# A change to a kernel

A Trainium2 kernel in Tile. Each change is traced through the code before it is run; then its result is given, and at the end why.

## The inputs

From the reference program:

~~~python
D_MODEL = 1024
BATCH = 1
SEQ = 256
DEPTH = 2
N_HEADS = 16
HEAD_DIM = D_MODEL // N_HEADS
N_KV_GROUPS = 4
HEADS_PER_GROUP = N_HEADS // N_KV_GROUPS
N_BRANCH = 3
CMP_LEN = 32
CMP_STRIDE = 16
CMP_HIDDEN = 4 * HEAD_DIM
SLC_LEN = 64
SLC_TOP_N = 16
WINDOW = 512
Q_BLOCK = 64
D_FF = 2816
CONV_WIDTH = 3
RMS_EPS = 1e-6
NEG_INF = -1e30
FORCE_SCORE = 1e30
kernel_name = "yoco_shortconv_nsa_macaron_trunk"
_drawn_inputs = setup_inputs
def setup_inputs(seed: int = 0) -> dict:
    key = jax.random.key(seed)
    ks = jax.random.split(key, 20)
    f32 = jnp.float32
    D = D_MODEL
    n_a = DEPTH // 2
    n_b = DEPTH - n_a
    kv_cols = N_BRANCH * 2 * N_KV_GROUPS * HEAD_DIM
    def dense(k, shape, fan_in):
        return jax.random.normal(k, shape, f32) * fan_in ** -0.5
    def small(k, shape, s):
        return jax.random.normal(k, shape, f32) * s
    return {
        "x": jax.random.normal(ks[0], (BATCH, SEQ, D), f32),
        "c": jax.random.normal(ks[1], (BATCH, D), f32),
        "ada_w": dense(ks[2], (DEPTH, D, 9 * D), D),
        "ada_b": small(ks[3], (DEPTH, 9 * D), 0.01),
        "norm_g": 1.0 + small(ks[4], (DEPTH, 3, 2, D), 0.05),
        "ffn_w_in": dense(ks[5], (DEPTH, 2, D, 2 * D_FF), D),
        "ffn_w_out": dense(ks[6], (DEPTH, 2, D_FF, D), D_FF),
        "a_w_in": dense(ks[7], (n_a, D, 3 * D), D),
        "a_conv": dense(ks[8], (n_a, CONV_WIDTH, D), CONV_WIDTH),
        "a_w_out": dense(ks[9], (n_a, D, D), D),
        "kv_norm_g": 1.0 + small(ks[10], (D,), 0.05),
        "kv_ada_w": dense(ks[11], (D, 2 * D), D),
        "kv_ada_b": small(ks[12], (2 * D,), 0.01),
        "kv_w": dense(ks[13], (D, kv_cols), D),
        "cmp_pos": small(ks[14], (2, CMP_LEN, HEAD_DIM), 0.1),
        "cmp_w1": dense(ks[15], (2, CMP_LEN * HEAD_DIM, CMP_HIDDEN), CMP_LEN * HEAD_DIM),
        "cmp_w2": dense(ks[16], (2, CMP_HIDDEN, HEAD_DIM), CMP_HIDDEN),
        "b_w_in": dense(ks[17], (n_b, D, N_HEADS * HEAD_DIM + N_BRANCH * N_HEADS), D),
        "b_w_out": dense(ks[18], (n_b, N_HEADS * HEAD_DIM, D), N_HEADS * HEAD_DIM),
    }
def setup_inputs(seed=0):
    import zlib
    import numpy as np
    out = dict(_drawn_inputs(seed))
    spreads = {}
    factors = {'ada_b': 2.838, 'kv_norm_g': 3.079, 'kv_ada_b': 8.0, 'cmp_pos': 9.158}
    for name, (base, spread) in spreads.items():
        noise = np.random.default_rng([zlib.crc32(name.encode()), seed]).standard_normal(out[name].shape)
        drawn = base * np.exp(spread * noise) if base else spread * noise
        out[name] = jnp.asarray(drawn.astype(out[name].dtype))
    for name, factor in factors.items():
        out[name] = (out[name] * factor).astype(out[name].dtype)
    return out
~~~

## The kernel

This version passes the check below. Parts that the changes do not touch are left out, as marked.

~~~python
from contextlib import ExitStack
import numpy as np
import concourse.bass as bass
import concourse.tile as tile
from concourse import mybir
from concourse._compat import with_exitstack
F32 = mybir.dt.float32
F32R = mybir.dt.float32r
AF = mybir.ActivationFunctionType
OP = mybir.AluOpType
AX = mybir.AxisListType
D = 1024
S = 256
KC = 8
FC = 22
NH = 16
EPS = 1e-6
ADA = [(1, 0, 2), (4, 3, 5), (7, 6, 8), (19, 18, None), (10, 9, 11), (13, 12, 14), (16, 15, 17)]
# ... lines 19 to 25 stand in the diff
    G_HEAD = 0.8
    def __init__(self, ctx, tc, aps):
        self.tc, self.nc, self.a = tc, tc.nc, aps
        self.const = ctx.enter_context(tc.tile_pool(name="const", bufs=1))
        self.wp = ctx.enter_context(tc.tile_pool(name="wp", bufs=1))
# ... lines 31 to 43 stand in the diff
        return self.pool
# ... lines 45 to 98 stand in the diff
        self.n_dma = self.n_spl = 0
    def w_dma(self, upto):
        while self.n_dma < min(upto, len(self.plan)):
            src, keys, _, n = self.plan[self.n_dma]
            t = self.wp.tile([128, 2048], F32, name="raw", bufs=self.RAW)
            w = n * max(len(keys), 1)
            self.nc.sync.dma_start(t[:, :w], src)
            self.raw[self.n_dma] = t
            self.n_dma += 1
    def fwd(self, n, g=0.0):
# ... lines 109 to 121 left out
        for i, last, hi, lo, raw in todo:
# ... lines 123 to 152 left out
    def g_dma(self, upto):
        while self.n_gd < min(upto, len(self.g_order)):
            t = self.gp.tile([128, D], F32, name="graw", bufs=self.GEM)
            self.nc.sync.dma_start(t, self.a["ada"][self.n_gd])
            self.g_raw[self.n_gd] = t
            self.n_gd += 1
# ... lines 159 to 191 left out
    def pump(self, rate):
        self.credit += rate
        while self.credit >= 1:
            self.g_step()
            self.credit -= 1
    def bank(self, name="in"):
        return self.ps.tile([128, 512], F32, name=name, bufs=2)
    def mm3(self, out, xh, xl, wh, wl, start, stop):
        mm = self.nc.tensor.matmul
# ... lines 201 to 210 stand in the diff
                self.mm3(o, self.hx[:, k, 0, ts], self.hx[:, k, 1, ts], wh[:, sl], wl[:, sl], k == 0, k == KC - 1)
# ... lines 212 to 228 stand in the diff
        o = self.bank("tr")
        for i in range(n):
            self.nc.tensor.transpose(o[:, i * 128:i * 128 + 128], src[:, i * 128:i * 128 + 128], self.ident)
        return o[:, :n * 128].rearrange("p (n t) -> p n t", n=n)
    def hilo(self, h, src):
        self.nc.scalar.activation(h[0], src, AF.Copy)
        self.nc.vector.tensor_sub(h[1], src, h[0].bitcast(F32))
    def row_of(self, m):
        self.g_need(m)
        for c in range(2):
            o = self.bank("tr")
            for i in range(4):
                self.nc.tensor.transpose(o[:, i * 128:i * 128 + 128],
                                         self.mod[:, m, 4 * c + i:4 * c + i + 1].to_broadcast([128, 128]), self.ident)
            self.nc.scalar.activation(self.G[:, c * 512:c * 512 + 512], o, AF.Copy)
    def squares(self, src, name, c):
        nc = self.nc
# ... lines 246 to 252 stand in the diff
            add(s[:, 2:3], s[:, 0:1], self.eps)
            return None
# ... lines 255 to 320 stand in the diff
        return self.pool.tile([128, 2, 2, S], F32R, name="H", bufs=4)
    def evac_in(self, o):
        nc = self.nc
        sg = self.tmp.tile([128, 256], F32, name="sg")
        ht = self.tmp.tile([128, 256], F32, name="ht", bufs=4)
        nc.scalar.activation(sg, o[:, 0:256], AF.Silu)
        nc.vector.tensor_mul(ht, o[:, 256:512], sg)
        return ht
    def turn_in(self, ht, H, t):
        ts = slice(t * 128, t * 128 + 128)
        o = self.turned(ht, 2)
# ... lines 332 to 392 stand in the diff
            if p < 2:
                cs = self.tmp.tile([128, 256], F32, name="sg")
# ... lines 395 to 404 stand in the diff
                    if t:
                        for i in range(2):
                            k = 4 * q + 2 * p + i
                            y = y1[:, k, :]
                            nc.vector.tensor_scalar(y, v[:, i, 2:], self.cw[:, 2, k:k + 1], None, op0=OP.mult)
                            nc.vector.scalar_tensor_tensor(y, v[:, i, 1:1 + S], self.cw[:, 1, k:k + 1], y,
# ... lines 411 to 456 stand in the diff
        for u in range(2):
            wh, wl = self.unit(*name, u)
            for k in range(4 * u, 4 * u + 4):
                for c in range(2):
                    sl = slice((k % 4 * 2 + c) * 128, (k % 4 * 2 + c) * 128 + 128)
                    hh, hl = self.hx[:, k, 0, :], self.hx[:, k, 1, :]
# ... lines 463 to 533 stand in the diff
            for j in range(8):
                jj = i * 8 + j
# ... lines 536 to 544 stand in the diff
        for e in range(2):
            o = self.bank("tr")[:, :120].rearrange("p (i n) -> p i n", i=2)
            for i in range(2):
                nc.tensor.transpose(o[:, i, :], self.hid[e][:60, i * 128:i * 128 + 128], self.ident[:60, :60])
            t = self.pool.tile([128, 2, 60], F32, name="hT", bufs=2)
            nc.vector.tensor_copy(t, o)
            self.hT.append(t)
    def cmp_keys(self):
        nc = self.nc
        kp = self.bank("tr")[:, :60]
# ... lines 555 to 570 left out
    def cmp_values(self):
        nc = self.nc
        vp = self.bank("tr")[:, :128].rearrange("p (a d) -> p a d", a=2)
        for a in range(2):
            for i in range(2):
                nc.tensor.matmul(vp[:, a, :], self.rep[a][:, i].rearrange("p c n -> p (c n)"), self.w2[:, i, 128:192],
                                 start=a == 0 and i == 0, stop=a == 1 and i == 1, skip_group_check=True)
        for a in range(2):
            nc.vector.tensor_mul(self.BD[:, 4 * a:4 * a + 4].rearrange("p c (h d) -> p (c h) d", h=2),
                                 vp[:, a, None, :].to_broadcast([128, 8, 64]),
                                 self.rmask[:, :, None].to_broadcast([128, 8, 64]))
    def att_pool(self):
        nc = self.nc
# ... lines 584 to 601 stand in the diff
        wh, wl = self.unit("q1", i - 2, u)
        for k in range(4 * u, 4 * u + 4):
            for c in range(2):
                sl = slice((k % 4 * 2 + c) * 128, (k % 4 * 2 + c) * 128 + 128)
                self.mm3(self.qo[:, c, :], wh[:, sl], wl[:, sl], self.hx[:, k, 0, :], self.hx[:, k, 1, :],
# ... lines 607 to 622 left out
        nc.scalar.activation(gv, o, AF.Exp, scale=-1.0)
# ... lines 624 to 653 left out
        self.cp = sf
# ... lines 655 to 658 left out
    def heads(self):
# ... lines 660 to 662 left out
        zb = self.Z.rearrange("p k t -> p (k t)")
        st = {}
# ... lines 665 to 673 stand in the diff
            for br in range(2):
                mm(s0[:, br, :], self.Q[p, c, 0:128], self.KT[p, br, c // 4, 0:128], start=br == 0, stop=br == 1,
                   skip_group_check=True)
            st[i] = (s0, s1)
        p3 = ap.tile([128, 512], F32, name="p3")
        self.small = ap.tile([128, 3, S], F32, name="small")
        def p_of(i):
            if i % 4 < 2:
                p = zb[:, i % 4 * 768:i % 4 * 768 + 768]
                p0, p1 = p[:, 512:], p[:, :512]
            else:
                p0 = self.small[:, i % 2, :]
# ... lines 686 to 749 left out
        done = fin = None
        for i in range(NH):
# ... lines 752 to 771 left out
            if i and i % 2 == 0:
                done = pv(i // 2 - 1)
# ... lines 774 to 777 left out
            if i < 4 or 8 <= i < 10:
                self.fwd(1)
            if i > 3:
                self.pump(self.G_HEAD)
# ... lines 782 to 829 stand in the diff
        self.Z = c.tile([128, 2, D], F32, name="z")
        self.hx = c.tile([128, KC, 2, S], F32R, name="hx")
        self.G = c.tile([128, D], F32, name="g")
        self.sc = self.gp.tile([128, D], F32, name="sc")
        self.mod = c.tile([128, 20, 8], F32, name="mod")
# ... lines 835 to 837 left out
        self.ident = sm[:, 320:448]
        self.r, self.r2 = [None, None], [None, None]
# ... lines 840 to 845 left out
        def first_dma():
            k = len(wf)
            if k % 2 == 0:
                wf.append(self.wp.tile([128, 2048], F32, name="raw", bufs=self.RAW))
            else:
                wf.append(wf[-1])
# ... lines 852 to 858 stand in the diff
        self.kvg = sm[:, 256:264]
        self.cw = sm[:, 264:288].rearrange("p (t k) -> p t k", t=3)
# ... lines 861 to 864 left out
        one = c.tile([128, KC], F32, name="one")
        nc.vector.tensor_scalar(one, self.modb[:, 1, :], 1.0, None, op0=OP.add)
        for t in range(2):
            for h in range(2):
                self.r2[t] = self.squares(self.X[:, t, h * 512:h * 512 + 512], "x%d" % t, h)
# ... lines 870 to 880 stand in the diff
            self.g_step()
            v = self.mod[:, 1, k:k + 1]
            nc.vector.scalar_tensor_tensor(v, v, one[:, k:k + 1], self.ng[:, 0, 0, 0, k:k + 1], op0=OP.add, op1=OP.mult)
            v = self.mod[:, 0, k:k + 1]
            nc.vector.tensor_add(v, v, self.modb[:, 0, k:k + 1])
            if k < 5:
# ... lines 887 to 908 stand in the diff
                self.turn_in(ht[b, t], self.Hs[b], t)()
        return first
    def run(self):
        self.w_init()
# ... lines 913 to 943 stand in the diff
    ca = np.ascontiguousarray
    r["x"] = ca(f["x"][0].reshape(2, 128, D).transpose(1, 0, 2))
    r["c"] = ca(f["c"])
    ada = np.concatenate([f["ada_w"].transpose(0, 2, 1).reshape(18, D, D), f["kv_ada_w"].T.reshape(2, D, D)])
    ada = ada.reshape(20, KC, 128, D)
# ... lines 949 to 958 left out
    def cols512(w, parts):
        v = w.reshape(2, 4, 128, -1).transpose(0, 2, 1, 3)
        return ca(np.stack([np.concatenate([v[..., o:o + n] for o, n in p], -1) for p in parts])).reshape(len(parts), 2, 128, 2048)
    def cols256(w, pairs):
        v = w.reshape(KC, 128, -1).transpose(1, 0, 2)
        return ca(np.stack([np.concatenate([v[:, :, o:o + 128] for o in p], -1) for p in pairs])).reshape(len(pairs), 128, 2048)
# ... lines 965 to 973 left out
    cu = [((D + p * 256, 256), (2 * D + p * 256, 256)) for p in range(4)]
    bb = [((q * 512, 512),) for q in range(2)]
    r["cv"] = cols512(aw, [cu[0], cu[1], bb[0], cu[2], cu[3], bb[1]])
# ... lines 977 to 983 stand in the diff
    heads = [(2 * (c // 4) + h) * 4 + c % 4 for c in range(8) for h in range(2)]
    order = np.concatenate([np.arange(64) + 64 * h for h in heads])
    bw = f["b_w_in"][0]
    r["q0"] = cols512(bw[:, order], [((0, 512),)])[0]
# ... lines 988 to 993 left out
def consts(heads):
    big = 1e32
# ... lines 996 to 1023 left out
~~~

## The check

Each version is built for the chip and then run in the instruction-level simulator with its race detector on. The run must end, and the outputs must be finite and agree with the reference within bounds. A version can fail by a data race, a semaphore race, a deadlock, NaN or inf, wrong values, a read of memory that it has not written, or a refusal by the build. The simulator fills memory that was never written with NaN and refuses most reads of bytes that still belong to an earlier tile. Tile gives a tile its slot at its first write; tiles of one tag take their slots in the order in which the code first writes them, while other ready work may be reordered; a deadlock over slots is found when the kernel is built.

## Change 1, to the kernel above

~~~diff
--- before.py
+++ after.py
@@ -19,7 +19,7 @@
 class Trunk:
     RAW = 3
     UNITS = 6
-    GEM = 4
+    GEM = 3
     G_FFN = (1.2, 1.1, 1.0, 0.35)
     G_CONV = 0.75
     G_KV = 0.5
@@ -31,13 +31,10 @@
         self.tmp = ctx.enter_context(tc.tile_pool(name="tmp", bufs=2))
         self.ps = ctx.enter_context(tc.tile_pool(name="ps", bufs=1, space=bass.MemoryType.PSUM))
         self.gp = ctx.enter_context(tc.tile_pool(name="gp", bufs=1))
-        self.low = ctx.enter_context(ExitStack())
         self.big = ctx.enter_context(ExitStack())
-        self.lower("cp")
         ctx.enter_context(tc.manual_schedule())
-    def lower(self, name):
-        self.low.close()
-        self.pers = self.low.enter_context(self.tc.tile_pool(name=name, bufs=1))
+    def quarter(self):
+        return self.wp.tile([128, 1024], F32, name="quarter", bufs=5)
     def swap(self, name):
         self.big.close()
         self.pool = self.big.enter_context(self.tc.tile_pool(name=name, bufs=1))
@@ -45,54 +42,59 @@
     def w_init(self):
         a = self.a
         p = self.plan = []
-        def wi(n, b, pools="AA"):
-            for h in range(2):
-                p.append((a["wi"][n, b, h], [("wi", n, b, 2 * h + i) for i in range(2)], pools[h], 1024))
         def half(name, src, h, pool="A"):
             p.append((src, [(*name, 2 * h + i) for i in range(2)], pool, 1024))
+        def wi(n, b, h, pool="A"):
+            half(("wi", n, b), a["wi"][n, b, h], h, pool)
         def wo(n, b):
             p.append((a["wo"][n, b], [("wo", n, b, i) for i in range(2)], "B", 1024))
-        def ffn(n, b0):
-            for b in range(b0, 10):
-                half(("wi", n, b + 1), a["wi"][n, b + 1, 0], 0)
-                if b0:
-                    for q in ((0, 1) if b == b0 else (b - 1,)):
-                        wo(n, q)
-                elif b:
-                    wo(n, b - 1)
-                half(("wi", n, b + 1), a["wi"][n, b + 1, 1], 1)
+        def ffn(n, late, pools="AAAB"):
+            if not late:
+                for i in range(4):
+                    wi(n, i // 2, i % 2, pools[i])
+                if n == 1:
+                    wi(n, 2, 0)
+                    wo(n, 0)
+                else:
+                    wo(n, 0)
+                    wi(n, 2, 0)
+                wi(n, 2, 1)
+            for b in range(2, 10):
+                wi(n, b + 1, 0)
+                if late and b == 2:
+                    wo(n, 0)
+                wo(n, b - 1)
+                wi(n, b + 1, 1)
             wo(n, 9)
             wo(n, 10)
-        def cv(j, h):
-            half(("cv", j), a["cv"][j, h], h)
-        wi(0, 2)
-        ffn(0, 2)
-        cv(0, 0), cv(0, 1)
-        for j in range(1, 6):
+        def cv(j, h, pool="A"):
+            half(("cv", j), a["cv"][j, h], h, pool)
+        wi(0, 2, 0), wi(0, 2, 1)
+        ffn(0, True)
+        for j in range(6):
             cv(j, 0)
             if j in (3, 4):
                 half(("ao",), a["ao"][j - 3], j - 3, "B")
-            cv(j, 1)
+            cv(j, 1, "AB"[j == 1])
         half(("ao",), a["ao"][2], 2)
         half(("ao",), a["ao"][3], 3)
-        wi(1, 0, "AB")
-        ffn(1, 0)
+        ffn(1, False, "ABAB")
         for h in range(2):
             half(("vv",), a["vv"][h], h)
-        for i in range(4):
-            half(("kw", i), a["kw"][i], 0)
-        p.extend((a["w1"][i], [], None, 2048) for i in range(4))
-        wi(2, 0)
-        ffn(2, 0)
+        for h in range(2):
+            half(("kk",), a["kk"][h], h, "AB"[h])
+        for i in range(2):
+            half(("kw", i), a["kw"][i], 0, "B")
+        ffn(2, False)
         for h in range(2):
             half(("q0",), a["q0"][h], h)
         p.append((a["bg"], [("bg", 0)], "A", 384))
+        p.extend((a["w1"][i], [], None, 2048) for i in range(4))
         for i in range(2):
             half(("q1", i), a["q1"][i], 0)
         for i in range(4):
             half(("bo",), a["bo"][i], i, "AAAB"[i])
-        wi(3, 0, "BA")
-        ffn(3, 0)
+        ffn(3, False, "BAAB")
         self.units = [(i, u) for i, q in enumerate(p) for u in range(len(q[1]))]
         self.whole = [i for i, q in enumerate(p) if not q[1]]
         self.raw, self.spl = {}, {}
@@ -201,10 +203,10 @@
         mm(out, xh, wh, start=start, stop=False, skip_group_check=True)
         mm(out, xh, wl, start=False, stop=False, skip_group_check=True)
         mm(out, xl, wh, start=False, stop=stop, skip_group_check=True)
-    def prod(self, name, t):
-        o = self.bank()
+    def prod(self, name, t, o=None, us=range(4)):
+        o = o or self.bank()
         ts = slice(t * 128, t * 128 + 128)
-        for u in range(4):
+        for u in us:
             wh, wl = self.unit(*name, u)
             for k in (2 * u, 2 * u + 1):
                 sl = slice(k % 2 * 512, k % 2 * 512 + 512)
@@ -212,17 +214,19 @@
             if t:
                 self.spl.pop((*name, u))
         return o
-    def prod_out(self, t, rows, first, last, free=True):
+    def prod_out(self, t, rows, first, last, each=None):
         ts = slice(t * 128, t * 128 + 128)
         if first:
-            self.y[t] = self.ps.tile([128, D], F32, name="y", bufs=2)
+            self.y[t] = [self.ps.tile([128, 512], F32, name="y", bufs=4) for _ in range(2)]
         un = [self.unit(*key) for _, key in rows]
         for c in range(2):
             sl = slice(c * 512, c * 512 + 512)
             for i, (h, _) in enumerate(rows):
-                self.mm3(self.y[t][:, sl], h[:, 0, ts], h[:, 1, ts], un[i][0][:, sl], un[i][1][:, sl],
+                self.mm3(self.y[t][c], h[:, 0, ts], h[:, 1, ts], un[i][0][:, sl], un[i][1][:, sl],
                          first and i == 0, last and i == len(rows) - 1)
-        if t and free:
+            if each:
+                each(c)
+        if t:
             for _, key in rows:
                 self.spl.pop(key)
     def turned(self, src, n):
@@ -246,7 +250,7 @@
         if c == 0:
             self.st = {**getattr(self, "st", {}), name: self.tmp.tile([128, 4], F32, name="st" + name)}
         s = self.st[name]
-        nc.scalar.activation(self.tmp.tile([128, 512], F32, name="junk"), src, AF.Square, scale=1.0 / 32,
+        nc.scalar.activation(self.tmp.tile([128, 512], F32, name="junk", bufs=1), src, AF.Square, scale=1.0 / 32,
                              accum_out=s[:, c:c + 1])
         add = lambda o, x, y, op=OP.add: nc.gpsimd.tensor_tensor(o, x, y, op=op)
         if c == 0:
@@ -255,66 +259,75 @@
         add(s[:, 3:4], s[:, 2:3], s[:, 1:2])
         add(s[:, 2:3], s[:, 3:4], self.mhalf, OP.pow)
         return s[:, 2:3]
-    def post_y(self, t, c):
+    def mean_y(self, t, c):
+        self.r[t] = self.squares(self.y[t][c], "y%d" % t, c)
+    def gated(self, t, c):
         sl = slice(c * 512, c * 512 + 512)
-        y = self.y[t][:, sl]
-        self.r[t] = self.squares(y, "y%d" % t, c)
-        self.nc.vector.tensor_mul(self.Z[:, t, sl], y, self.G[:, sl])
-    def post_x(self, t, c, sq=True):
+        self.nc.vector.tensor_mul(self.Z[:, t, sl], self.y[t][c], self.G[:, sl])
+    def post_x(self, t, c):
         sl = slice(c * 512, c * 512 + 512)
         x = self.X[:, t, sl]
         self.nc.vector.scalar_tensor_tensor(x, self.Z[:, t, sl], self.r[t], x, op0=OP.mult, op1=OP.add)
-        if sq:
-            self.r2[t] = self.squares(x, "x%d" % t, c)
+    def mean_x(self, t, c):
+        self.r2[t] = self.squares(self.X[:, t, c * 512:c * 512 + 512], "x%d" % t, c)
     def normed(self, t, c):
         sl = slice(c * 512, c * 512 + 512)
         self.nc.vector.tensor_scalar(self.Z[:, t, sl], self.X[:, t, sl], self.r2[t], None, op0=OP.mult)
-    def h_of(self, k, p, ts, ma, mb, n=128):
-        nc = self.nc
-        a, b = self.mod[:, ma, k:k + 1], self.mod[:, mb, k:k + 1]
-        h = self.tmp.tile([128, n], F32, name="h32", bufs=4)
-        hi = self.hx[:, k, 0, ts]
-        if k % 2 or n > 128:
-            nc.scalar.activation(h, p, AF.Identity, bias=b, scale=a)
-            nc.scalar.activation(hi, h, AF.Copy)
-        else:
-            nc.scalar.activation(hi, p, AF.Identity, bias=b, scale=a)
-            nc.vector.tensor_scalar(h, p, a, b, op0=OP.mult, op1=OP.add)
-        nc.vector.tensor_sub(self.hx[:, k, 1, ts], h, hi.bitcast(F32))
-        return h
-    def h_half(self, t, c, ma, mb, between=()):
+    def h_turned(self, t):
+        return [self.turned(self.Z[:, t, c * 512:c * 512 + 512], 4) for c in range(2)]
+    def h_split(self, t, p, ma, mb, between={}):
+        nc = self.nc
         ts = slice(t * 128, t * 128 + 128)
-        o = self.turned(self.Z[:, t, c * 512:c * 512 + 512], 4)
-        def rest():
-            for i in range(4):
-                self.h_of(4 * c + i, o[:, i, :], ts, ma, mb)
-                if i < len(between):
-                    between[i]()
-        return rest
-    def turn_over(self, second, ma, mb, first_in, mid=None):
+        a, b = self.mod[:, ma, :], self.mod[:, mb, :]
+        hi, lo = self.hx[:, :, 0, ts], self.hx[:, :, 1, ts]
+        h = [self.tmp.tile([128, 4, 128], F32, name="h32") for _ in range(2)]
+        for k in range(4):
+            nc.scalar.activation(h[0][:, k, :], p[0][:, k, :], AF.Identity, bias=b[:, k:k + 1], scale=a[:, k:k + 1])
+            nc.scalar.activation(hi[:, k, :], h[0][:, k, :], AF.Copy)
+            if k == 0:
+                nc.vector.tensor_mul(h[1], p[1], a[:, 4:8, None].to_broadcast([128, 4, 128]))
+            nc.vector.tensor_sub(lo[:, k, :], h[0][:, k, :], hi[:, k, :].bitcast(F32))
+            if k == 0:
+                nc.vector.tensor_add(h[1], h[1], b[:, 4:8, None].to_broadcast([128, 4, 128]))
+            if k in between:
+                between[k]()
+        nc.scalar.activation(hi[:, 4:8, :], h[1], AF.Copy)
+        nc.vector.tensor_sub(lo[:, 4:8, :], h[1], hi[:, 4:8, :].bitcast(F32))
+    def turn_over(self, rows, ma, mb, first, mid=None, more=(1, 2)):
         self.g_need(ma)
         self.g_need(mb)
+        def each0(c):
+            if c == 0 and mid:
+                mid()
+            self.mean_y(0, c)
+            self.gated(0, c)
+        def each1(c):
+            if c == 0:
+                for i in range(2):
+                    self.post_x(0, i)
+                    self.mean_x(0, i)
+                self.gated(1, 0)
+                self.mean_y(1, 0)
+        self.prod_out(0, rows, False, True, each0)
+        self.prod_out(1, rows, False, True, each1)
+        self.normed(0, 0)
+        self.normed(0, 1)
+        self.mean_y(1, 1)
+        self.gated(1, 1)
         P = lambda f, *a: lambda: f(*a)
-        self.post_y(0, 0)
-        self.post_y(0, 1)
-        second()
-        self.post_x(0, 0)
-        self.post_x(0, 1)
-        self.post_y(1, 0)
-        self.normed(0, 0)
-        e0 = self.h_half(0, 0, ma, mb, [P(self.post_y, 1, 1), P(self.post_x, 1, 0), P(self.post_x, 1, 1)])
-        self.normed(0, 1)
-        e1 = self.h_half(0, 1, ma, mb, [P(self.normed, 1, 0), P(self.normed, 1, 1)])
-        e0()
-        e1()
-        b0 = first_in(0)
-        e0 = self.h_half(1, 0, ma, mb)
-        e1 = self.h_half(1, 1, ma, mb)
-        if mid:
-            mid(b0)
-        e0()
-        e1()
-        return b0
+        self.h_split(0, self.h_turned(0), ma, mb, {1: P(self.post_x, 1, 0), 2: P(self.post_x, 1, 1)})
+        for i in range(2):
+            self.mean_x(1, i)
+        first[0]()
+        self.fwd(more[0])
+        self.normed(1, 0)
+        self.normed(1, 1)
+        self.fwd(more[1])
+        first[1]()
+        p = self.h_turned(1)
+        first[2]()
+        self.h_split(1, p, ma, mb)
+        first[3]()
     def ffn_pool(self):
         self.swap("fp")
     def H_tile(self):
@@ -332,61 +345,82 @@
         return lambda: self.hilo((H[:, :, 0, ts], H[:, :, 1, ts]), o)
     def rows(self, n, b):
         return [(self.Hs[b][:, i], ("wo", n, b, i)) for i in range(2)]
-    def ffn(self, n, b0, first, mg, nxt):
+    def pair(self, name, evac):
+        o = {}
+        def p0():
+            o[0] = self.prod((*name, 0), 0)
+        def p1():
+            evac(0, 0, o.pop(0))
+            o[1] = self.prod((*name, 1), 0, None, range(2))
+        def p2():
+            self.prod((*name, 1), 0, o[1], range(2, 4))
+        def p3():
+            evac(1, 0, o.pop(1))
+        return p0, p1, p2, p3
+    def ffn_first(self, n):
+        self.ht = {}
+        return self.pair(("wi", n), lambda b, t, o: self.ht.__setitem__((b, t), self.evac_in(o)))
+    def ffn_head(self, n):
         g = self.G_FFN[n]
+        ht = self.ht
+        H = self.Hs = {b: self.H_tile() for b in range(2)}
+        o = self.prod(("wi", n, 0), 1)
+        for b in range(2):
+            self.turn_in(ht[b, 0], H[b], 0)()
+        self.fwd(2, g)
+        ht[0, 1] = self.evac_in(o)
+        o = self.prod(("wi", n, 1), 1)
+        self.turn_in(ht[0, 1], H[0], 1)()
+        self.fwd(2, g)
+        ht[1, 1] = self.evac_in(o)
         self.y = [None, None]
+        self.prod_out(0, self.rows(n, 0), True, False)
+        self.turn_in(ht[1, 1], H[1], 1)()
+        self.fwd(2, g)
+        self.prod_out(1, self.rows(n, 0), True, False)
+    def ffn(self, n, mg, nxt, first=None):
+        g = self.G_FFN[n]
         Hs = self.Hs
-        late = None
-        wait = list(range(b0))
-        done = 0
-        for b in range(b0, 11):
+        wait = [1]
+        if first is not None:
+            wait = [0, 1]
+            self.y = [None, None]
+        new = first is not None
+        for b in range(2, 11):
             last = b == 10
-            o = first if b == b0 and first is not None else self.prod(("wi", n, b), 0)
-            if late:
-                late()
-                late = None
-            h0 = self.evac_in(o) if last or b == b0 else None
+            o = self.prod(("wi", n, b), 0) if first is None else first
+            first = None
             self.fwd(3 if last else 2, g)
-            h0 = h0 or self.evac_in(o)
+            h0 = self.evac_in(o)
             o = self.prod(("wi", n, b), 1)
-            if not wait:
-                self.fwd(2, g)
-            else:
-                self.fwd(3 if last else 2 * len(wait), g)
+            self.fwd(3 if last else 2 * len(wait), g)
             h1 = self.evac_in(o)
             H = Hs[b] = self.H_tile()
+            self.turn_in(h0, H, 0)()
+            if last:
+                self.fwd(3)
+                return nxt(self.rows(n, 9) + self.rows(n, 10), lambda: self.turn_in(h1, H, 1)())
+            for i, q in enumerate(wait):
+                self.prod_out(0, self.rows(n, q), new and i == 0, False)
+            e = self.turn_in(h1, H, 1)
+            self.fwd(1, g / 2)
+            e()
+            self.fwd(1, g / 2)
+            for i, q in enumerate(wait):
+                self.prod_out(1, self.rows(n, q), new and i == 0, False)
+                Hs.pop(q)
+            new = False
+            wait = [b]
             if b == 7:
                 self.row_of(mg)
-            self.turn_in(h0, H, 0)()
-            if last:
-                rows = self.rows(n, 9) + self.rows(n, 10)
-                self.prod_out(0, rows, False, True)
-                def second():
-                    self.turn_in(h1, H, 1)()
-                    self.fwd(2)
-                    self.prod_out(1, rows, False, True)
-                return nxt(second)
-            if wait:
-                for i, q in enumerate(wait):
-                    self.prod_out(0, self.rows(n, q), done == 0 and i == 0, False)
-                e = self.turn_in(h1, H, 1)
-                self.fwd(1, g / 2)
-                e()
-                self.fwd(1, g / 2)
-                for i, q in enumerate(wait):
-                    self.prod_out(1, self.rows(n, q), done == 0 and i == 0, False)
-                done += len(wait)
-            else:
-                late = lambda h1=h1, H=H: self.turn_in(h1, H, 1)()
-            wait = [b]
-    def conv(self, first, nxt):
-        nc = self.nc
-        self.y = [None, None]
+    def conv_first(self):
+        nc = self.nc
         y1 = self.Z.rearrange("p t c -> p (t c)").rearrange("p (k t) -> p k t", k=KC)
         V = {}
-        Hs = {}
+        Hs = self.Hs = {}
         zero = self.tmp.tile([128, 2], F32, name="zero", bufs=1)
         nc.vector.memset(zero, 0.0)
+        then = self.then = {}
         def evac(j, t, o):
             ts = slice(t * 128, t * 128 + 128)
             q, p = divmod(j, 3)
@@ -395,10 +429,10 @@
                 vt = self.tmp.tile([128, 256], F32, name="ht", bufs=4)
                 nc.scalar.activation(cs, o[:, 0:256], AF.Copy)
                 nc.vector.tensor_mul(vt, o[:, 256:512], cs)
-                def then():
+                def f():
                     tr = self.turned(vt, 2)
                     if t == 0:
-                        V[j] = self.pers.tile([128, 2, 2 + S], F32, name="V", bufs=2)
+                        V[j] = self.quarter()[:, :2 * (2 + S)].rearrange("p (i t) -> p i t", i=2)
                         nc.vector.tensor_copy(V[j][:, :, 0:2], zero[:, None, :].to_broadcast([128, 2, 2]))
                     v = V[j]
                     nc.scalar.activation(v[:, :, 2 + t * 128:130 + t * 128], tr, AF.Copy)
@@ -411,46 +445,52 @@
                                                            op0=OP.mult, op1=OP.add)
                             nc.vector.scalar_tensor_tensor(y, v[:, i, :S], self.cw[:, 0, k:k + 1], y,
                                                            op0=OP.mult, op1=OP.add)
-                return then
-            bs = self.pers.tile([128, 512], F32, name="bs", bufs=2)
-            nc.scalar.activation(bs, o, AF.Copy)
-            def then():
-                tr = self.turned(bs, 4)
-                m = self.pers.tile([128, 4, 128], F32, name="m", bufs=2)
-                nc.vector.tensor_mul(m, tr, y1[:, 4 * q:4 * q + 4, ts])
-                for i in range(2):
-                    if t == 0:
-                        Hs[2 * q + i] = self.H_tile()
-                    H = Hs[2 * q + i]
-                    self.hilo((H[:, :, 0, ts], H[:, :, 1, ts]), m[:, 2 * i:2 * i + 2, :])
-            return then
+            else:
+                bm = self.quarter()
+                bs, m = bm[:, :512], bm[:, 512:].rearrange("p (i t) -> p i t", i=4)
+                nc.scalar.activation(bs, o, AF.Copy)
+                def f():
+                    tr = self.turned(bs, 4)
+                    nc.vector.tensor_mul(m, tr, y1[:, 4 * q:4 * q + 4, ts])
+                    for i in range(2):
+                        if t == 0:
+                            Hs[2 * q + i] = self.H_tile()
+                        H = Hs[2 * q + i]
+                        self.hilo((H[:, :, 0, ts], H[:, :, 1, ts]), m[:, 2 * i:2 * i + 2, :])
+            then[j, t] = f
+        self.evac = evac
+        return self.pair(("cv",), evac)
+    def conv(self, nxt):
         g = self.G_CONV
-        then = None
-        o = first
-        for j in range(6):
-            if j:
-                o = self.prod(("cv", j), 0)
-            if then:
-                then()
-            if j == 0:
-                then = evac(j, 0, o)
-            self.fwd(3 if j in (2, 3) else 2, g)
-            if j:
-                then = evac(j, 0, o)
+        Hs, evac, then = self.Hs, self.evac, self.then
+        self.y = [None, None]
+        o = self.prod(("cv", 0), 1)
+        then[0, 0]()
+        then[1, 0]()
+        self.fwd(2, g)
+        evac(0, 1, o)
+        o = self.prod(("cv", 1), 1)
+        then[0, 1]()
+        self.fwd(2, g)
+        evac(1, 1, o)
+        for j in range(2, 6):
+            o = self.prod(("cv", j), 0)
+            then[j - 1, 1]()
+            self.fwd(2, g)
+            evac(j, 0, o)
             o = self.prod(("cv", j), 1)
-            then()
-            self.fwd(3 if j in (2, 3) else 2, g)
-            then = evac(j, 1, o)
+            then[j, 0]()
+            self.fwd(4 if j in (2, 3) else 2, g)
+            evac(j, 1, o)
             if j == 4:
                 self.row_of(5)
         rows = lambda a, b: [(Hs[k // 2][:, k % 2], ("ao", k)) for k in range(a, b)]
         self.prod_out(0, rows(0, 4), True, False)
-        then()
+        then[5, 1]()
         self.fwd(2, g)
         self.prod_out(1, rows(0, 4), True, False)
-        self.fwd(2, g)
-        self.prod_out(0, rows(4, 8), False, True)
-        return nxt(lambda: self.prod_out(1, rows(4, 8), False, True))
+        self.fwd(2)
+        return nxt(rows(4, 8), None)
     def proj(self, name):
         o = self.bank().rearrange("p (c t) -> p c t", c=2)
         mm = self.nc.tensor.matmul
@@ -463,71 +503,82 @@
                     self.mm3(o[:, c, :], wh[:, sl], wl[:, sl], hh, hl, k == 0 and c == 0, k == KC - 1)
             self.spl.pop((*name, u))
         return o
+    def kv_evac(self, b, t, o):
+        nc = self.nc
+        if b == 0:
+            nc.scalar.activation(self.VN[:, t], o.rearrange("p (b k) -> p b k", b=2), AF.Copy)
+            return
+        ks = self.tmp.tile([128, 4, 128], F32, name="h32")
+        nc.scalar.activation(ks.rearrange("p n t -> p (n t)"), o, AF.Copy)
+        def f():
+            tr = self.turned(ks.rearrange("p n t -> p (n t)"), 4)
+            nc.scalar.activation(self.KT[:, :, :, t * 128:t * 128 + 128], tr.rearrange("p (b a) t -> p b a t", b=2),
+                                 AF.Copy)
+        self.then[t] = f
+    def kv_first(self):
+        v = lambda t, **k: t.rearrange("p (a b c) -> p a b c", **k)
+        self.KT = v(self.quarter(), a=2, b=2)
+        self.VN = v(self.quarter(), a=2, b=2)
+        self.BD = self.quarter().rearrange("p (a b) -> p a b", a=8)
+        self.KC = self.const.tile([128, 2, 32], F32, name="KC")
+        self.then = {}
+        o = {}
+        def p0():
+            o[0] = self.prod(("vv",), 0)
+        def p1():
+            self.kv_evac(0, 0, o[0])
+            o[1] = self.prod(("kk",), 0, None, range(2))
+        def p2():
+            self.prod(("kk",), 0, o[1], range(2, 4))
+        def p3():
+            self.kv_evac(1, 0, o[1])
+        return p0, p1, p2, p3
     def kv_side(self, first):
-        nc, a = self.nc, self.a
-        kp = self.pool
-        pp = self.pers
-        self.KT = pp.tile([128, 2, 2, S], F32, name="KT")
-        self.VN = pp.tile([128, 2, 2, S], F32, name="VN")
-        self.BD = pp.tile([128, 8, 128], F32, name="BD")
-        self.KC = pp.tile([128, 2, 32], F32, name="KC")
-        self.w2 = kp.tile([128, 2, 192], F32, name="w2")
-        nc.sync.dma_start(self.w2, a["w2"])
-        self.rmask = kp.tile([128, 8], F32, name="rmask")
-        nc.sync.dma_start(self.rmask, a["cst"][:, 768:776])
-        T2 = self.T2 = kp.tile([128, 2, 4, S], F32, name="T2")
+        nc = self.nc
         g = self.G_KV
-        def vn(t, o):
-            nc.scalar.activation(self.VN[:, t], o.rearrange("p (b k) -> p b k", b=2), AF.Copy)
-        vn(0, first)
-        self.fwd(2, g)
-        o = self.prod(("vv",), 1)
-        vn(1, o)
-        self.fwd(2, g)
+        T2 = []
         for e in range(2):
             b = self.proj(("kw", e))
+            if e == 0:
+                self.then[0]()
+            T2.append(self.H_tile().rearrange("p a b t -> p (a b) t").bitcast(F32))
             kc = self.BD[:, 4 * e:4 * e + 4].rearrange("p (a b) n -> p a (b n)", a=2)
             nc.scalar.activation(kc, b, AF.Copy)
-            v = T2[:, e].rearrange("p (a h) t -> p a h t", h=2)
+            v = T2[e].rearrange("p (a h) t -> p a h t", h=2)
             nc.gpsimd.dma_start(v[0:64, :, 0, :], kc[0:64])
             nc.gpsimd.dma_start(v[0:64, :, 1, :], kc[64:128])
             nc.gpsimd.dma_start(v[64:128, :, 0, 0:S - 1], kc[0:64, :, 1:])
             nc.gpsimd.dma_start(v[64:128, :, 1, 0:S - 1], kc[64:128, :, 1:])
-            self.fwd(2, g)
-        for br in range(2):
-            b = self.proj(("kw", 2 + br))
-            nc.scalar.activation(self.KT[:, br], b, AF.Copy)
-            if br:
-                self.pump(g)
-            bT = self.blocks_of(br)
-            if br == 0:
-                bT0 = bT
+            self.fwd(0 if e else 2, g)
         self.g_need(10)
         self.g_need(9)
-        e = [self.h_half(0, c, 10, 9) for c in range(2)]
-        self.compress(0, bT0)
-        e[0]()
-        e[1]()
-        e = [self.h_half(1, c, 10, 9) for c in range(2)]
-        self.compress(1, bT)
-        e[0]()
-        e[1]()
+        o = self.prod(("vv",), 1)
+        p = self.h_turned(0)
+        self.h_split(0, p, 10, 9)
+        self.kv_evac(0, 1, o)
         self.fwd(2, g)
-        self.cmp_hidden()
-        self.cmp_keys()
-        self.cmp_values()
+        o = self.prod(("kk",), 1)
         self.fwd(2, g)
-    def blocks_of(self, e):
-        bT = self.pool.tile([128, 16, 4, 15], F32, name="bT", bufs=2)
+        self.kv_evac(1, 1, o)
+        self.bT = [self.blocks_of(e, T2[e]) for e in range(2)]
+        first[0]()
+        self.then[1]()
+        self.fwd(2, g)
+        p = self.h_turned(1)
+        first[1]()
+        self.h_split(1, p, 10, 9)
+        first[2]()
+        first[3]()
+    def blocks_of(self, e, T2):
+        bT = self.quarter()[:, :960].rearrange("p (j g n) -> p j g n", j=16, g=4)
         for g in range(4):
-            src = self.T2[:, e, g, :]
+            src = T2[:, g, :]
             ov = bass.AP(tensor=src.tensor, offset=src.offset, ap=[list(src.ap[0]), [2, 16], [16, 15]])
             self.nc.vector.tensor_add(bT[:, :, g, :], ov, self.pos[:, e, :, None].to_broadcast([128, 16, 15]))
         return bT
-    def compress(self, e, bT):
-        nc = self.nc
-        if e == 0:
-            self.hid = []
+    def compress(self, e):
+        nc = self.nc
+        bT = self.bT[e]
         o = self.bank()[:, :S]
         for i in range(2):
             w, free = self.w_whole()
@@ -536,9 +587,11 @@
                 nc.tensor.matmul(o[:60], bT[:, jj].rearrange("p g n -> p (g n)"), w[:, j * 256:j * 256 + 256],
                                  start=jj == 0, stop=jj == 15)
             free()
-        hd = self.pool.tile([128, S], F32, name="hd", bufs=2)
-        nc.scalar.activation(hd[:60], o[:60], AF.Gelu_apprx_tanh)
-        self.hid.append(hd)
+        def then():
+            hd = self.pool.tile([128, S], F32, name="hd", bufs=2)
+            nc.scalar.activation(hd[:60], o[:60], AF.Gelu_apprx_tanh)
+            self.hid[e] = hd
+        return then
     def cmp_hidden(self):
         nc = self.nc
         self.hT = []
@@ -584,18 +637,37 @@
         ap = self.swap("ap")
         self.cst = cs = ap.tile([128, self.a["cst"].shape[1]], F32, name="cst")
         nc.sync.dma_start(cs, self.a["cst"])
+        self.w2 = ap.tile([128, 2, 192], F32, name="w2")
+        nc.sync.dma_start(self.w2, self.a["w2"])
         self.dist = cs[:, 0:256]
         self.biasc = cs[:, 256:768]
+        self.rmask = cs[:, 768:776]
         self.someok = cs[:, 776:778]
         self.Q = ap.tile([128, KC, S], F32, name="q")
         self.G3 = ap.tile([128, 2, 3, 16], F32, name="G3")
-    def q_first(self, t, o):
+        self.hid = {}
+    def q_evac(self, t, o):
         qs = self.pool.tile([128, 512], F32, name="qs", bufs=2)
         self.nc.scalar.activation(qs, o, AF.Copy, scale=-0.125)
         def then():
             tr = self.turned(qs, 4)
             self.nc.scalar.activation(self.Q[:, 0:4, t * 128:t * 128 + 128], tr, AF.Copy)
         return then
+    def q_first(self):
+        o = {}
+        def p0():
+            o[0] = self.prod(("q0",), 0)
+        def p1():
+            self.att_pool()
+            o[1] = self.q_evac(0, o[0])
+            o[2] = self.compress(0)
+        def p2():
+            o[3] = self.compress(1)
+        def p3():
+            o[2]()
+            o[3]()
+            self.then = o[1]
+        return p0, p1, p2, p3
     def q_half(self, i, u):
         if u == 0:
             self.qo = self.bank().rearrange("p (c t) -> p c t", c=2)
@@ -665,9 +737,8 @@
         def scores(i):
             c, h = divmod(i, 2)
             p = slice(64 * h, 64 * h + 64)
-            s = self.ps.tile([128, D], F32, name="y", bufs=2)
-            s1 = s[:, 0:512].rearrange("p (b k) -> p b k", b=2)
-            s0 = s[:, 512:768].rearrange("p (b k) -> p b k", b=2)
+            s1, s0 = (self.ps.tile([128, 512], F32, name="y", bufs=4)[:, :n].rearrange("p (b k) -> p b k", b=2)
+                      for n in (512, 256))
             for br in range(2):
                 mm(s1[:, br, :], self.Q[p, c, 128:256], self.KT[p, br, c // 4, :], start=br == 0, stop=br == 1,
                    skip_group_check=True)
@@ -782,48 +853,54 @@
         done = pv(NH // 2 - 1)
         evac_hi(*done)
         evac_lo(*done)
-    def nsa(self, first, nxt):
-        then = self.q_first(0, first)
-        self.fwd(1)
+    def nsa(self, nxt):
         o = self.prod(("q0",), 1)
-        then()
-        then = self.q_first(1, o)
+        self.then()
+        self.cmp_hidden()
+        then = self.q_evac(1, o)
         self.gates()
         then()
-        self.fwd(1)
+        self.cmp_keys()
+        self.fwd(2)
+        self.cmp_values()
         self.heads()
         self.y = [None, None]
         self.ffn_pool()
         self.row_of(14)
         rows = lambda a, b: [(self.hx[:, k], ("bo", k)) for k in range(a, b)]
         self.prod_out(0, rows(0, 4), True, False)
+        self.fwd(4)
+        self.prod_out(1, rows(0, 4), True, False)
         self.fwd(2)
-        self.prod_out(1, rows(0, 4), True, False)
-        self.fwd(4)
-        self.prod_out(0, rows(4, 8), False, True)
-        return nxt(lambda: self.prod_out(1, rows(4, 8), False, True))
-    def end(self, second):
-        nc = self.nc
-        def out(t):
+        return nxt(rows(4, 8), None)
+    def end(self, rows, mid):
+        nc = self.nc
+        def out(t, c):
+            tr = self.turned(self.X[:, t, c * 512:c * 512 + 512], 4)
+            o = self.tmp.tile([128, 4, 128], F32, name="h32")
+            if c:
+                nc.vector.tensor_copy(o, tr)
+            else:
+                nc.scalar.activation(o, tr, AF.Copy)
+            nc.sync.dma_start(self.a["out"][:, 4 * c:4 * c + 4, t * 128:t * 128 + 128], o)
+        def each0(c):
+            if c == 0:
+                mid()
+            self.mean_y(0, c)
+            self.gated(0, c)
+        def each1(c):
+            if c == 0:
+                self.post_x(0, 0)
+                self.post_x(0, 1)
+            self.mean_y(1, c)
+            self.gated(1, c)
+        self.prod_out(0, rows, False, True, each0)
+        self.prod_out(1, rows, False, True, each1)
+        for t in range(2):
             for c in range(2):
-                tr = self.turned(self.X[:, t, c * 512:c * 512 + 512], 4)
-                o = self.tmp.tile([128, 4, 128], F32, name="junk")
-                if c:
-                    nc.vector.tensor_copy(o, tr)
-                else:
-                    nc.scalar.activation(o, tr, AF.Copy)
-                nc.sync.dma_start(self.a["out"][:, 4 * c:4 * c + 4, t * 128:t * 128 + 128], o)
-        for c in range(2):
-            self.post_y(0, c)
-        second()
-        for c in range(2):
-            self.post_x(0, c, False)
-        for c in range(2):
-            self.post_y(1, c)
-        out(0)
-        for c in range(2):
-            self.post_x(1, c, False)
-        out(1)
+                if t:
+                    self.post_x(1, c)
+                out(t, c)
     def start(self):
         nc, a, c = self.nc, self.a, self.const
         self.X = c.tile([128, 2, D], F32, name="x")
@@ -852,7 +929,7 @@
             nc.sync.dma_start(wf[k][:, k % 2 * 1024:k % 2 * 1024 + 1024], a["wf"][k])
         self.g_dma(2)
         first_dma()
-        self.g_dma(4)
+        self.g_dma(3)
         first_dma()
         self.modb = sm[:, 0:160].rearrange("p (m k) -> p m k", m=20)
         self.ng = sm[:, 160:256].rearrange("p (l s e k) -> p l s e k", l=2, s=3, e=2)
@@ -870,11 +947,11 @@
         for t in range(2):
             for h in range(2):
                 self.normed(t, h)
-        xT = [self.ps.tile([128, D], F32, name="y", bufs=2) for _ in range(2)]
+        xT = [self.ps.tile([128, 512], F32, name="y", bufs=4) for _ in range(4)]
         for t in range(2):
             for k in range(KC):
-                at = k % 4 * 256 + t * 128
-                nc.tensor.transpose(xT[k // 4][:, at:at + 128], self.Z[:, t, k * 128:k * 128 + 128], self.ident)
+                at = k % 2 * 256 + t * 128
+                nc.tensor.transpose(xT[k // 2][:, at:at + 128], self.Z[:, t, k * 128:k * 128 + 128], self.ident)
         wave = [[self.bank("tr" if b else "in") for _ in range(2)] for b in range(2)]
         for k in range(KC):
             self.g_step()
@@ -887,22 +964,28 @@
                 self.g_dma(self.n_g + self.GEM)
             if k + 2 < KC:
                 first_dma()
-            h = self.h_of(k, xT[k // 4][:, k % 4 * 256:k % 4 * 256 + 256], slice(0, S), 1, 0, S)
+            h = self.tmp.tile([128, 4, 128], F32, name="h32").rearrange("p n t -> p (n t)")[:, :S]
+            nc.scalar.activation(h, xT[k // 2][:, k % 2 * 256:k % 2 * 256 + 256], AF.Identity,
+                                 bias=self.mod[:, 0, k:k + 1], scale=self.mod[:, 1, k:k + 1])
+            nc.scalar.activation(self.hx[:, k, 0, :], h, AF.Copy)
+            nc.vector.tensor_sub(self.hx[:, k, 1, :], h, self.hx[:, k, 0, :].bitcast(F32))
             for b in range(2):
                 for t in range(2):
                     at = k % 2 * 1024 + b * 512
                     nc.tensor.matmul(wave[b][t], h[:, t * 128:t * 128 + 128], wf[k][:, at:at + 512],
                                      start=k == 0, stop=k == KC - 1, skip_group_check=True)
-            if k % 2 and k > 2:
+            if k % 2 and 2 < k < 6:
                 self.w_dma(k // 2)
+            if k == 6:
+                self.w_dma(3)
+                self.fwd(2)
         self.g_done |= {0, 1}
-        self.w_dma(3)
         self.Hs = {b: self.H_tile() for b in range(2)}
-        self.fwd(4)
         ht = {}
         for t in range(2):
             for b in range(2):
                 ht[b, t] = self.evac_in(wave[b][t])
+        self.fwd(2)
         first = self.prod(("wi", 0, 2), 0)
         for b in range(2):
             for t in range(2):
@@ -913,31 +996,23 @@
         self.g_init()
         self.ffn_pool()
         first = self.start()
-        def over(name, ma, mb, n=None):
-            return lambda second: self.turn_over(second, ma, mb, lambda t: self.prod(name, t))
-        first = self.ffn(0, 2, first, 2, over(("cv", 0), 4, 3))
-        first = self.conv(first, over(("wi", 1, 0), 7, 6))
-        def to_kv(second):
-            return self.turn_over(second, 19, 18, lambda t: self.prod(("vv",), t))
-        self.Hs = {}
-        first = self.ffn(1, 0, first, 8, to_kv)
-        self.big.close()
-        self.lower("kv")
-        self.swap("kp")
-        self.kv_side(first)
-        self.ffn_pool()
-        self.Hs = {}
-        first = self.ffn(2, 0, None, 11, over(("q0",), 13, 12))
-        self.att_pool()
-        first = self.nsa(first, over(("wi", 3, 0), 16, 15))
-        self.Hs = {}
-        self.ffn(3, 0, first, 17, self.end)
+        def over(first, ma, mb, **more):
+            return lambda rows, mid: self.turn_over(rows, ma, mb, first(), mid, **more)
+        self.ffn(0, 2, over(self.conv_first, 4, 3), first)
+        self.conv(over(lambda: self.ffn_first(1), 7, 6, more=(2, 2)))
+        self.ffn_head(1)
+        self.ffn(1, 8, over(self.kv_first, 19, 18))
+        self.kv_side(self.ffn_first(2))
+        self.ffn_head(2)
+        self.ffn(2, 11, over(self.q_first, 13, 12, more=(0, 0)))
+        self.nsa(over(lambda: self.ffn_first(3), 16, 15, more=(2, 2)))
+        self.ffn_head(3)
+        self.ffn(3, 17, self.end)
 @with_exitstack
 def trunk_kernel(ctx, tc, aps):
     t = Trunk(ctx, tc, aps)
     t.run()
     t.big.close()
-    t.low.close()
 def lay(inp):
     f = {n: np.asarray(v) for n, v in inp.items()}
     r = {}
@@ -977,7 +1052,8 @@
     r["ao"] = rows2(f["a_w_out"][0])
     kv = f["kv_w"]
     r["vv"] = cols512(kv, [((768, 256), (1280, 256))])[0]
-    r["kw"] = cols256(kv, [(o * 256, o * 256 + 128) for o in (0, 1, 2, 4)])
+    r["kk"] = cols512(kv, [((512, 256), (1024, 256))])[0]
+    r["kw"] = cols256(kv, [(o * 256, o * 256 + 128) for o in (0, 1)])
     r["w1"] = ca(f["cmp_w1"].reshape(2, 2, 8, 128, 256).transpose(0, 1, 3, 2, 4)).reshape(4, 128, 2048)
     w2 = f["cmp_w2"].reshape(2, 2, 128, 64)
     r["w2"] = ca(np.concatenate([w2[0], w2[0], w2[1]], -1).transpose(1, 0, 2))
~~~

### Trace

**Step 1. The hunks.**
- Constants: `GEM` 4→3 (`graw` slots of 4 KiB). The `low`/`pers` pools go and `quarter` (5 slots of 4 KiB, pool `wp`) comes.
- `w_init`: new order and A/B pools for the weight units; `kk` added, `kw` cut to two, `w1` moved behind `bg`.
- `prod` takes a bank and a unit range. `prod_out` uses four one-bank `y` tiles and a callback.
- `junk` has 1 slot. `post_y` is split into `mean_y`/`gated`. `h_split` replaces `h_of`, with `h32` 2 slots of 2 KiB.
- `turn_over`, `pair`, `ffn_first`, `ffn_head`, `ffn`, `conv_first`, `conv`: the first two products of a phase move into the turnover.
- `kv_first`, `kv_side`, `blocks_of`, `compress`: K through `kk`; T2 in `H` tiles; bT in quarters; compression moved to `q_first`.
- `att_pool` loads `w2`; `rmask` is a slice of `cst`. `scores` uses two `y` tiles. `end`, `start`, `run` and `lay` follow.

**Step 2. PSUM.** `in` 2 + `tr` 2 + `y` 4 = 8 banks, the whole memory. Each `y` is 2 KiB. In `start`, `xT` takes four `y`, with k at tile k//2, column k%2·256, written and read alike. `scores` takes two `y` per head, as many banks as before, each with its own `start=br == 0`.

**Step 3. Split accumulation.** Does `prod(..., 0, None, range(2))` then `range(2, 4)` keep one group? k runs 0..3 then 4..7 in the same bank, with start only at k=0 and stop at k=7. The transposes between go to `tr`. `t` is 0, so no unit is popped. The group is intact.

**Step 4. `in` and `tr` banks in a turnover.** `h_turned(0)` holds both `tr`, and `h_split` reads both. `first[0]` takes `in` #1; `first[1]` evacuates it and opens #2. `h_turned(1)` holds both `tr` while `first[2]` runs; does any `first[2]` transpose? `pair` and kv only multiply; q's p2 is `compress(1)`, which uses `bank()`. In q, p1 reads `o[0]` before `compress(0)`, so compress 0 and 1 hold the two `in` banks until p3. No cycle.

**Step 5. Unit slots.** The pool sizes stand in left-out lines; `UNITS = 6` and four `wo` units at a phase's end suggest 6 A and 4 B.
- ffn 0: wi2 is 4 A; fwd(2) gives wi(3,0), 6 A; t=1 pops 4; fwd(4) gives wo0 and wo1, 4 B.
- Middle trip: fwd(2) wi(b+1,0), pop 4, fwd(2) wo(b-1), product, then 1+1 units of wi(b+1,1).
- Into conv: cv0 4 A, cv1 2 A + 2 B. In conv fwd(4) at j=2,3 covers `ao` (B) and cv's second half. ao4–7 are 4 A, wi(1,0) then A and B: 6 A, 2 B.
- Into kv: vv 4 A, kk 2 A + 2 B; kw0 makes 4 B and is popped by `proj`, then kw1.
- Into q: q0 4 A and bg 1 A, with `more=(0, 0)` before `w1`.
- Into ffn 3: bo6,7 in B plus wi(3,0,0) in B is 4; later wi(3,1,1) after bo is popped.

The order of demand equals the plan's order everywhere.

**Step 6. Raw slots in `start`.** `k == 6` now calls `w_dma(3)` before `fwd(2)`. The tiles are wf0, wf1, wf2, plan0 (k=3), wf3 (k=4), plan1 (k=5), plan2 (k=6), on 3 slots. At plan2 the live ones are plan0, wf3 and plan1. Is that a deadlock? plan2's DMA waits on the sync queue. `fwd(2)` reads plan0's two units on compute engines, already loaded, into empty A slots; those reads do not need plan2, and they end plan0. Even wf3's matmuls at k=7 need no later sync DMA, since chunk 7 was issued at k=5. Other ready work may proceed, so the wait is met, provided the schedule does not block all engines at a write; that mode's code is not printed.

**Step 7. `graw`.** Two `g_step` calls per k: n_gd 3 → 5 → 7 → 9 → 11 → 13 at k=4. Steps 12 and 13 at k=6 need row 13. With GEM=4 n_gd stopped at 14 while k=7 needed rows 14 and 15, so `g_step` must load rows itself; its lines are left out.

**Step 8. Quarters.** Conv writes V0, V1, bm(2,0), bm(2,1), V3, V4, bm(5,0), bm(5,1). V0 dies at `then[0, 1]`, V1 at `then[1, 1]`, before bm(2,0) is written; at most five live. Then VN, KT, BD, bT0, bT1: exactly five, all conv's dead, none requested later. KC is in `const`.

**Step 9. H tiles and T2.** T2 takes two of four `H` slots after ffn 1's last `prod_out`. `blocks_of` reads them before `ffn_head(2)` writes H. The upper half is filled for columns 0..254; the pattern's last element is 2·15 + 16·14 = 254. Nothing unwritten is read. Both sides of the GpSimd DMAs are F32 through `bitcast`, so no cast.

**Step 10. hx and Z.** `h_split(0, ..., 10, 9)` overwrites hx t=0 after both `kw`, vv t=0 and kk t=0. kk t=1 reads only the t=1 half. `h_split(1)` follows kk t=1. Z keeps the normalised X until `h_turned(1)`. In conv, `y1` aliases Z; it is first written at `then[0, 1]`, after `h_turned(1)`, and last read at `then[5, 1]`, before `gated`.

**Step 11. Statistics.** `r[0]` becomes real at each0(1), before `post_x(0, i)`; `mean_y(1, 1)` precedes `post_x(1, 0)`; `mean_x` precedes each `normed`. In `end`, each0(1) and each1(1) give r before use.

**Step 12. New operands.** `tensor_mul(h[1], p[1], a[...])` has one PSUM input, which VectorE may take (the Trainium skill's PSUM page allows at most one). Shapes are [128,4,128]. No GpSimd operand is in PSUM. `ks` uses `h32`: ks0 is read at `then[0]` before `h_split(0)`; ks1 at `then[1]` before `h_split(1)`.

**Step 13. K layout.** `kk` columns are 512+256 and 1024+256, the old kw offsets 2 and 4. The four turned blocks are (branch, group pair), stored as `KT[:, b, a, t]`. Same values.

**Step 14. Pool swap.** `att_pool` in q's p1 closes `fp` after the last `H` reads. `w2`, `cst` and `hid` precede `then` and `cmp_hidden`. `self.pos` is not from `kp`.

**Step 15. Space.** In the fp phase: +20 KiB quarters, −4 `graw`, −2 `junk`, about −12 `low`: near +2 KiB. In `ap` a further 6.4 KiB or so, `rep` included. The total cannot be formed.

**Step 16. Weighing.** No certain fault is found. The riskiest new access is plan2's DMA with all raw slots live, closed by `self.fwd(2)` right after it, which ends plan0. Space and the unseen slot counts remain open. The forecast is a pass.

Verdict before the run: it passes the check (chance of passing: 75 in 100).

### Result

The version passed the check. It also gave the right result on a Trainium2 chip.

## Why change 1 passed

A near version deadlocked:

~~~text
DeadlockException: Deadlock detected!
Tile h32_6191 (needed by I-6194, InstTensorTensor from kernel.py::288) is waiting for a slot of tag 'h32' (without tag= or offset=, a tile's tag is its name) of pool 'tmp' (bufs=2); all of that tag's slots are held by h32_6136, h32_6190.
Tile in_6222 (needed by I-6223, InstMatmult from kernel.py::203) is waiting for a slot of tag 'in' (without tag= or offset=, a tile's tag is its name) of pool 'ps' (bufs=2); all of that tag's slots are held by in_6138, in_6169.
[cut]
~~~

From that version to this one:

~~~diff
--- before.py
+++ after.py
@@ -648,5 +648,5 @@
         self.hid = {}
     def q_evac(self, t, o):
-        qs = self.tmp.tile([128, 4, 128], F32, name="h32").rearrange("p n t -> p (n t)")
+        qs = self.pool.tile([128, 512], F32, name="qs", bufs=2)
         self.nc.scalar.activation(qs, o, AF.Copy, scale=-0.125)
         def then():
@@ -659,4 +659,5 @@
             o[0] = self.prod(("q0",), 0)
         def p1():
+            self.att_pool()
             o[1] = self.q_evac(0, o[0])
             o[2] = self.compress(0)
@@ -664,5 +665,4 @@
             o[3] = self.compress(1)
         def p3():
-            self.att_pool()
             o[2]()
             o[3]()
~~~

The tightest place is the turnover into attention. `first[1]()` runs `p1` of `q_first`, which makes `qs`. Only `self.then()` in `nsa` reads it, after `first[2]()`, `h_split(1, p, ma, mb)` and `first[3]()`. `h_split` writes two `h32` tiles that live together, `h[0]` and `h[1]`, and the tag has two slots.

The near version made `qs` an `h32` tile. The message shows the tag full with h32_6136 and h32_6190, likely `qs` and `h[0]`, while I-6194, an InstTensorTensor, likely `tensor_mul(h[1], ...)`, needs h32_6191. `qs` cannot end before `self.then()`, which is written later. The two `in` banks held by in_6138 and in_6169 are likely the `compress` results. `o[2]()` and `o[3]()` in `p3` would release them, but `p3` follows the stuck split. So in_6222, likely for `self.prod(("q0",), 1)`, waits too.

Here `qs = self.pool.tile([128, 512], F32, name="qs", bufs=2)` leaves both `h32` slots to the split, and `self.att_pool()` moved to the head of `p1` makes `self.pool` the attention pool before that tile is made. The rule, from the check's text and the message: a tile held across code that needs every slot of its tag deadlocks at build where its last read cannot run before that code.

The trace in hindsight. One sentence was false: step 5 ended with "The order of demand equals the plan's order everywhere". For `n == 1` the plan puts `wi(n, 2, 0)` before `wo(n, 0)`, while `ffn_head` multiplies with `wo` 0 before `ffn` uses `wi` 2; `bg` likewise stands before `w1`, while `compress` runs before `gates`. The plan only splits such units earlier than their use, and the pass shows that the slots bear it. Steps 4 and 14 came nearest the deciding place. Step 4 followed both `in` banks to `p3`, and step 14 saw `att_pool` ahead of the new tiles. Step 12 counted `h32` for `ks` in the kv phase, but no step asked which tag `qs` uses or how long it lives across `h_split(1)`. Step 16 instead named the `raw` slots in `start` as the riskiest. Step 5 (sizes of A and B), step 6 (scheduling), step 7 (rows loaded inside `g_step`), the `self.pos` remark in step 14 and step 15 (total space) rested on left-out lines or a guess. The pass settles that the build fits and finds no deadlock.

To carry over. When a change moves work of the next phase into a turnover, list each tile written there and read only after it, and check that its tag leaves enough slots for every tile the code between holds together, as `h_split` holds two of `h32`.
